# A change to a kernel

A Trainium2 kernel in Tile. Each change is traced through the code before it is run; then its result is given, and at the end why.

## The inputs

From the reference program:

~~~python
D_MODEL = 1024
BATCH = 1
SEQ = 512
DEPTH = 2
CTX_LEN = 256
GRID_W = 64
N_MIXERS = 3
N_MOD = 9
MACARON_WEIGHT = 0.5
D_FF = 256 * ((8 * D_MODEL // 3 + 255) // 256)
NORM_EPS = 1e-6
ROPE_THETA = 10000.0
Q_BLOCK = 128
DA_HEAD_DIM = 64
DA_HEADS = D_MODEL // (2 * DA_HEAD_DIM)
DA_WIDTH = DA_HEADS * 2 * DA_HEAD_DIM
HG_KEY = 128
HG_VAL = 128
HG_HEADS = D_MODEL // HG_VAL
HG_KW = HG_HEADS * HG_KEY
HG_VW = HG_HEADS * HG_VAL
HG_CHUNK = 64
GQA_HEAD_DIM = 128
GQA_Q_HEADS = D_MODEL // GQA_HEAD_DIM
GQA_KV_HEADS = GQA_Q_HEADS // 4
GQA_GROUP = GQA_Q_HEADS // GQA_KV_HEADS
GQA_Q_W = GQA_Q_HEADS * GQA_HEAD_DIM
GQA_KV_W = GQA_KV_HEADS * GQA_HEAD_DIM
N_DA = (DEPTH + N_MIXERS - 1) // N_MIXERS
N_HG = (DEPTH + N_MIXERS - 2) // N_MIXERS
N_GQA = (DEPTH + N_MIXERS - 3) // N_MIXERS
kernel_name = "hybrid_interleaved_dit_block"
_drawn_inputs = setup_inputs
def setup_inputs(seed: int = 0) -> dict:
    key = jax.random.key(seed)
    ks = jax.random.split(key, 24)
    def nrm(k, shape, scale):
        return scale * jax.random.normal(k, shape, jnp.float32)
    def gain(k, shape):
        return 1.0 + 0.02 * jax.random.normal(k, shape, jnp.float32)
    return {
        "x": nrm(ks[0], (BATCH, SEQ, D_MODEL), 1.0),
        "c": nrm(ks[1], (BATCH, D_MODEL), 1.0),
        "ctx": nrm(ks[2], (BATCH, CTX_LEN, D_MODEL), 1.0),
        "c_ctx": nrm(ks[3], (D_MODEL,), 1.0),
        "w_mod": nrm(ks[4], (DEPTH, D_MODEL, N_MOD * D_MODEL), 0.5 * D_MODEL ** -0.5),
        "b_mod": nrm(ks[5], (DEPTH, N_MOD * D_MODEL), 0.01),
        "norm_g": gain(ks[6], (DEPTH, 6, D_MODEL)),
        "ffn_w_in": nrm(ks[7], (DEPTH, 2, D_MODEL, 2 * D_FF), D_MODEL ** -0.5),
        "ffn_w_out": nrm(ks[8], (DEPTH, 2, D_FF, D_MODEL), D_FF ** -0.5),
        "da_w_qkv": nrm(ks[9], (N_DA, D_MODEL, 3 * DA_WIDTH), D_MODEL ** -0.5),
        "da_lambda": nrm(ks[10], (N_DA, 4, DA_HEAD_DIM), 0.1),
        "da_subln": gain(ks[11], (N_DA, 2 * DA_HEAD_DIM)),
        "da_w_o": nrm(ks[12], (N_DA, DA_WIDTH, D_MODEL), DA_WIDTH ** -0.5),
        "hg_w_in": nrm(ks[13], (N_HG, D_MODEL, 3 * HG_KW + 2 * HG_VW), D_MODEL ** -0.5),
        "hg_lower_bound": nrm(ks[14], (2, DEPTH, HG_KW), 0.5),
        "hg_norm": gain(ks[15], (N_HG, HG_VAL)),
        "hg_w_o": nrm(ks[16], (N_HG, HG_VW, D_MODEL), HG_VW ** -0.5),
        "gqa_w_qkv": nrm(ks[17], (N_GQA, D_MODEL, GQA_Q_W + 2 * GQA_KV_W), D_MODEL ** -0.5),
        "gqa_q_norm": gain(ks[18], (N_GQA, GQA_HEAD_DIM)),
        "gqa_k_norm": gain(ks[19], (N_GQA, GQA_HEAD_DIM)),
        "gqa_w_o": nrm(ks[20], (N_GQA, GQA_Q_W, D_MODEL), GQA_Q_W ** -0.5),
    }
def setup_inputs(seed=0):
    import zlib
    import numpy as np
    out = dict(_drawn_inputs(seed))
    spreads = {}
    factors = {'norm_g': 3.425, 'da_subln': 7.79, 'hg_lower_bound': 5.276, 'hg_norm': 8.0}
    for name, (base, spread) in spreads.items():
        noise = np.random.default_rng([zlib.crc32(name.encode()), seed]).standard_normal(out[name].shape)
        drawn = base * np.exp(spread * noise) if base else spread * noise
        out[name] = jnp.asarray(drawn.astype(out[name].dtype))
    for name, factor in factors.items():
        out[name] = (out[name] * factor).astype(out[name].dtype)
    return out
~~~

## The kernel

This version passes the check below. Parts that the changes do not touch are left out, as marked.

~~~python
import bisect
import math
from contextlib import ExitStack
from functools import partial
from itertools import chain
import concourse.bass as bass
import concourse.tile as tile
from concourse import mybir
from concourse._compat import with_exitstack
F32 = mybir.dt.float32
F32R = mybir.dt.float32r
U32 = mybir.dt.uint32
AF = mybir.ActivationFunctionType
ALU = mybir.AluOpType
AX = mybir.AxisListType
PSUM = bass.MemoryType.PSUM
DRAM = bass.MemoryType.DRAM
P = 128
D = 1024
KC = D // P
NLAT = 512
NCTX = 256
NTOK = NLAT + NCTX
LT = NLAT // P
CT = NCTX // P
NT = LT + CT
DFF = 2816
FC = DFF // P
EPS = 1e-6
HEADS = 8
TAIL = 5
NPAIR = HEADS // 2
LAM_INIT = 0.8 - 0.6 * math.exp(-0.3 * 0)
GROUPS = [(0, 1), (1, 3), (4, 3), (7, 3), (10, 3), (13, 3), (16, 3), (19, 3)]
# ... lines 35 to 60 left out
):
    nc = tc.nc
    ctx.enter_context(tc.manual_schedule())
    def pool(name, bufs=1, space=None, side=None):
        kw = {}
        if space is not None:
            kw["space"] = space
        if side is not None:
            kw["side"] = side
        return tc.tile_pool(name=name, bufs=bufs, reuse_waits="tile", **kw)
    dram = ctx.enter_context(tc.tile_pool(name="dram", bufs=1, space=DRAM))
    per = ctx.enter_context(pool("per"))
    rawp = ctx.enter_context(pool("rawp", 3))
    hlp = ctx.enter_context(pool("hlp", 3))
    sm = ctx.enter_context(pool("sm", 4))
    cur = {}
    def tmp(shape, dtype=F32):
        return cur["tmp"].tile(shape, dtype, tag="tmp", name="tmp")
# ... lines 79 to 81 left out
    def ps_mm(shape):
        return mmp.tile(shape, F32, tag="mm", name="mm")
    def ps_tp(shape):
        return tpp.tile(shape, F32, tag="tp", name="tp")
    def ps_gv(shape):
        return gvp.tile(shape, F32, tag="gv", name="gv")
    x_d = dram.tile([NT, P, D], F32, name="x_d")
    gg_d = [dram.tile([2, D], F32, name=f"gg_d{i}") for i in range(6)]
    on_d = [[dram.tile([P, NTOK], F32, name=f"on_d{l}_{h}") for h in range(HEADS)] for l in range(2)]
    st_d = {
        (p, w): dram.tile([4, 2, 2, 32, NTOK], F32, name=f"st_d{p}{w}") for p in range(NPAIR) for w in "qk"
    }
    ident = per.tile([P, P], F32, name="ident")
    ones = per.tile([P, 1], F32, name="ones")
    epsc = per.tile([P, 1], F32, name="epsc")
    halfc = per.tile([P, 1], F32, name="halfc")
    cs = per.tile([P, KC, 2], F32, name="cs")
    pick = per.tile([P, 2, 32], F32, name="pick")
    bm = per.tile([P, 2, 9, KC], F32, name="bm")
    ng = per.tile([P, 2, 6, KC], F32, name="ng")
    modF = per.tile([P, 2, 9, KC, 2], F32, name="modF")
    Af = per.tile([P, 6, KC, 2], F32, name="Af")
    GGf = per.tile([P, 6, 2, KC], F32, name="GGf")
    craw = sm.tile([P, KC, 2], F32, name="craw", bufs=1)
# ... lines 106 to 113 left out
    class Jobs:
        def __init__(self):
            self.jobs = []
            self.pos = {}
            self.loaded = 0
            self.done = 0
            self.raws = {}
            self.res = {}
            self.limit = 0
            self.load_limit = 1 << 30
            self.gates = {}
            self.open = {True}
            self.units = []
        def add(self, key, src, shape, use, gate=None, unit=False):
            self.pos[key] = len(self.jobs)
            if gate is not None:
                self.gates[len(self.jobs)] = gate
            if unit:
                self.units.append(len(self.jobs))
            self.jobs.append((key, src, shape, use))
        def load_to(self, n):
            while self.loaded < min(n, len(self.jobs), self.load_limit):
                key, src, shape, _ = self.jobs[self.loaded]
                r = rawp.tile(shape, F32, tag="raw", name="raw")
                nc.sync.dma_start(out=r, in_=src)
                self.raws[self.loaded] = r
                self.loaded += 1
        def upto(self, n):
            n = min(n, self.limit, len(self.jobs))
            while self.done < n and self.gates.get(self.done, True) in self.open:
                self.load_to(self.done + 1)
                key, _, _, use = self.jobs[self.done]
                self.res[key] = use(self.raws.pop(self.done))
                self.done += 1
                self.load_to(self.done + 3)
        def look(self, key, ahead):
            j = bisect.bisect_right(self.units, self.pos[key]) + ahead - 1
            self.upto(self.units[min(j, len(self.units) - 1)] + 1)
        def need(self, key, ahead=0):
            self.upto(self.pos[key] + 1)
            if ahead:
                self.look(key, ahead)
            return self.res.pop(key)
    J = Jobs()
    def split(dst_hi, dst_lo, src):
        nc.scalar.copy(out=dst_hi, in_=src)
        nc.vector.tensor_tensor(out=dst_lo, in0=src, in1=dst_hi.bitcast(F32), op=ALU.subtract)
    def conv_unit(raw):
        n = raw.shape
        hl = hlp.tile([P, 2] + list(n[1:]), F32R, tag="hl", name="hl")
        split(hl[:, 0], hl[:, 1], raw)
        return hl
    def conv_wo(raw):
        hl = cur["wo"].tile([P, 2, D], F32R, tag="wo", name="wo")
        split(hl[:, 0], hl[:, 1], raw)
        return hl
    def conv_on(l, h):
        def use(raw):
            n = NTOK if l == 0 else NLAT
            o = cur["oT"][:, h] if h < TAIL else cur["fp"].tile([P, 2, NTOK], F32R, tag="a", name="oa", bufs=3)
            split(o[:, 0, :n], o[:, 1, :n], raw)
            return o
        return use
    class Mods:
        def __init__(self):
            self.steps = iter(())
            self.left = 0
            self.loaded = []
            self.queue = []
            self.now = 0
            self.credit = 0.0
            self.busy = False
            self.g = None
# ... lines 187 to 201 left out
        def load(self):
            if self.todo:
# ... lines 204 to 206 left out
                r = pl.tile([P, D], F32, tag=tag, name="mw", bufs={"mr": 2, "a": 3, "wo": 3}[tag])
# ... lines 208 to 231 left out
        def chunks(self):
            for (l, part) in self.parts:
                nm = 1 if l == 1 and part >= 5 else 2
                for h in range(2):
                    while self.busy:
                        yield False
                    acc = cur["fp"].tile([P, 2, 512], F32, tag="acc", name="acc", bufs=1)
# ... lines 239 to 256 left out
        def after(self, n, fn):
            self.queue.append((self.now + n, fn))
# ... lines 259 to 278 left out
        def evac(self, g):
            self.ge = tmp([P, 256])
            nc.vector.tensor_copy(self.ge, g[:, 0:256])
# ... lines 282 to 305 left out
        def gains(self, g, si):
            nc.tensor.transpose(g[0:16, 0:128], GGf[:, si].rearrange("p m c -> p (m c)"), ident)
            gt = sm.tile([16, P], F32, tag="gt", name="gt", bufs=1)
            nc.vector.tensor_copy(gt, g[0:16, 0:128])
            nc.gpsimd.dma_start(out=gg_d[si].rearrange("m (c p) -> (m c) p", p=P), in_=gt)
            self.g = None
        def pace(self, slots):
            self.credit = min(self.credit + self.left / max(slots, 1), 2.5)
            self.burst = 1
            while self.credit >= 1.0 and next(self.steps, False):
                self.credit -= 1.0
                self.burst += 1
        def due(self):
            self.now += 1
            ready = [f for n, f in self.queue if n <= self.now]
            self.queue = [e for e in self.queue if e[0] > self.now]
            for f in ready:
                f()
    M = Mods()
    def load_gg(si):
        g = []
        for m in range(2):
            g.append(cur["mr"].tile([P, D], F32, tag="mr", name="gg"))
            nc.gpsimd.dma_start(out=g[m], in_=gg_d[si][m:m + 1, :].to_broadcast([P, D]))
        return g
    def rstd_of(src, halves=False):
        junk = tmp([P, D])
        ms = sm.tile([P, 1], F32, tag="ms", name="ms")
        parts = [slice(0, 512), slice(512, D)] if halves else [slice(0, D)]
        for i, sl in enumerate(parts):
            acc = ms if i == 0 else sm.tile([P, 1], F32, tag="ms2", name="ms2", bufs=2)
# ... lines 337 to 339 left out
        r = sm.tile([P, 1], F32, tag="rs", name="rs")
        nc.gpsimd.tensor_tensor(out=r, in0=ms, in1=epsc, op=ALU.add)
        nc.gpsimd.tensor_tensor(out=r, in0=r, in1=halfc, op=ALU.pow)
        return r
    class Ticker:
        def __init__(self):
            self.gen = None
            self.acc = 0.0
            self.every = 1.0
            self.now = 0.0
            self.due = []
        def later(self, delay, fn):
            self.due.append((self.now + delay, fn))
            self.due.sort(key=lambda e: e[0])
        def __call__(self, cost):
            self.now += cost
            while self.due and self.due[0][0] <= self.now:
                self.due.pop(0)[1]()
            self.acc += cost
            while self.acc >= self.every:
                self.acc -= self.every
                if self.gen is not None and next(self.gen, self) is self:
                    self.gen = None
        def finish(self):
            while self.due:
                self.due.pop(0)[1]()
            if self.gen is not None:
                for _ in self.gen:
                    pass
            self.gen = None
    class Events:
        def __init__(self, events, scale=1):
            self.events = sorted(((i * scale, f) for i, f in events), key=lambda e: e[0])
            self.n = 0
        def __call__(self, cost=None):
            self.n += 1
            while self.events and (cost is None or self.events[0][0] <= self.n):
                self.events.pop(0)[1]()
    class Boundary:
        def __init__(self, si, y, xt, gg, nxt, nt, last=False, spill=False):
            self.si, self.y, self.xt, self.gg, self.nxt, self.nt = si, y, xt, gg, nxt, nt
            self.last, self.spill = last, spill
            self.r = {}
            self.r2 = {}
            self.yg = {}
            self.hT = None
            self.units = 0
            self.rest = {}
            self.look = {}
        def stage_a(self, t):
            y = self.y
            self.r[t] = rstd_of(y[:, t], self.last and t == self.nt - 1)
            self.yg[t] = tmp([P, D])
            nc.vector.tensor_tensor(out=self.yg[t], in0=y[:, t], in1=self.gg[0 if t < LT else 1], op=ALU.mult)
        def stage_b(self, t):
            yg, xt = self.yg[t], self.xt
            halves = self.last and t == self.nt - 1
            for sl in [slice(0, 512), slice(512, D)] if halves else [slice(0, D)]:
                nc.vector.scalar_tensor_tensor(
                    out=xt[:, t, sl], in0=yg[:, sl], scalar=self.r[t], in1=xt[:, t, sl], op0=ALU.mult, op1=ALU.add)
                if self.last:
                    nc.sync.dma_start(out=out[t * P:(t + 1) * P, sl], in_=xt[:, t, sl])
        def stage_n(self, t):
            self.r2[t] = rstd_of(self.xt[:, t])
            if self.spill:
                nc.scalar.dma_start(out=x_d[t], in_=self.xt[:, t])
        def stage_c(self, t):
            nc.scalar.activation(out=self.y[:, t], in_=self.xt[:, t], func=AF.Copy, scale=self.r2[t])
        def tail(self, emit_tile, extra={}):
            n = self.nt
            A, Bs, N, C = self.stage_a, self.stage_b, self.stage_n, self.stage_c
            for t in range(n):
                end = t == n - 1
                ev = list(extra.get(t, ()))
                if t >= 1:
                    ev.append((3, lambda t=t: A(t - 1)))
                if t >= 2:
                    ev.append((1, lambda t=t: Bs(t - 2)))
                if t >= 2 and not self.last:
                    ev.append((7, lambda t=t: N(t - 2)))
                if t >= 3 and not self.last and not (end and n == NT):
                    ev.append((2, lambda t=t: C(t - 3)))
                if end and n == LT and not self.last:
                    ev.append((8, lambda: Bs(n - 2)))
                if end and n == NT:
                    ev += [(0, lambda: self.advance(1)), (5, lambda: self.advance(2))]
                emit_tile(t, Events(ev, 2 if end and self.last else 1), end and self.last)
            if self.last:
                Bs(n - 2)
                A(n - 1)
                Bs(n - 1)
            elif n == NT:
                self.advance(3)
                Bs(4)
                C(2)
                C(3)
                A(5)
                self.rest = {1: [(N, 4), (Bs, 5)], 2: [(C, 4)], 3: [(N, 5)], 4: [(C, 5)]}
            else:
                C(1)
                N(2)
                self.advance(1)
                A(3)
                self.advance(2)
                C(2)
                self.rest = {-1: [(Bs, 3)], 0: [(N, 3)], 1: [(C, 3)]}
        def advance(self, n):
            if self.hT is None:
                self.hT = new_hT()
            hT = self.hT
            l, s = divmod(self.nxt, 3)
            while self.units < min(n, 2 * self.nt):
                b, k2 = divmod(self.units, 4)
                self.units += 1
# ... lines 454 to 470 left out
        def stream(self, mm):
            self.advance(2)
            self.flush(-1)
            for j in range(2 * self.nt):
                self.advance(j + self.look.get(j, 3))
                mm(j // 4, (2 * (j % 4), 2 * (j % 4) + 1))
                self.flush(j)
        def flush(self, j):
            for f, t in self.rest.get(j, ()):
                f(t)
    def new_hT():
        return per.tile([P, KC, 2, NTOK], F32R, tag="hT", name="hT")
    PASSES = ((0, 0), (0, 1), (1, 0))
    def mm_k(ps_ap, w, mv, k, nk=KC):
        for i, (a, b) in enumerate(PASSES):
            nc.tensor.matmul(
                out=ps_ap, lhsT=w[a], rhs=mv[b],
                start=(k == 0 and i == 0), stop=(k == nk - 1 and i == 2))
    def proj_banks(blocks, tick=None):
        for k in range(KC):
            for i, (u, v) in enumerate(PASSES):
                for w, ps, hT, a, b in blocks:
                    nc.tensor.matmul(out=ps, lhsT=w[:, u, k], rhs=hT[:, k, v, a:b],
                                     start=(k == 0 and i == 0), stop=(k == KC - 1 and i == 2))
            if tick:
                tick(3 * sum(e[4] - e[3] for e in blocks) / 2400.0)
    def proj(w, hT, pt, a, b, tick=None):
        for k in range(KC):
            mm_k(pt, (w[:, 0, k], w[:, 1, k]), (hT[:, k, 0, a:b], hT[:, k, 1, a:b]), k)
            if tick:
                tick(3 * (b - a) / 2400.0)
    limits = {}
    def unit_src(ap, k=KC):
        return ap.rearrange("p (k f) -> p k f", k=k)
    def add_ffn(l, i):
        for c in range(FC):
            for gu in range(2):
                J.add(("w", l, i, c, gu), unit_src(w_in[l, i, c, gu]), [P, KC, P], conv_unit, unit=True)
            J.add(("wo", l, i, c), w_out[l, i, c * P:(c + 1) * P, :], [P, D], conv_wo,
                  gate=(l, i, [c0 for c0, n in GROUPS if c0 <= c < c0 + n][0]))
        limits["ffn", l, i] = len(J.jobs) + 3
    add_ffn(0, 0)
    for p in range(NPAIR):
        for w in range(2):
            for ab in range(2):
                J.add(("dqk", p, w, ab), unit_src(da_qk[p, w, ab]), [P, KC, P], conv_unit, unit=True)
        for kh in range(2):
            J.add(("dv", p, kh), unit_src(da_v[p, kh], 4), [P, 4, 256], conv_unit, unit=True)
    def add_o(l, tag, wsrc):
        n = NTOK if l == 0 else NLAT
        def on(h):
            J.add((tag + "on", h), on_d[l][h][:, :n], [P, n], conv_on(l, h))
        def wo(h):
            J.add((tag + "wo", h), wsrc[h * P:(h + 1) * P, :], [P, D], conv_unit if h < TAIL else conv_wo, unit=h < TAIL)
        for h in range(TAIL):
            on(h)
            wo(h)
        limits[tag + "o"] = len(J.jobs)
        for h in range(TAIL, HEADS):
            wo(h)
        for h in range(TAIL, HEADS):
            on(h)
    limits["da"] = len(J.jobs)
    add_o(0, "d", da_wo)
    limits["dao2"] = len(J.jobs) + 3
    add_ffn(0, 1)
    add_ffn(1, 0)
    for h in range(HEADS):
        if h % 2 == 0:
            for kh in range(2):
                J.add(("hi", h // 2, kh), unit_src(hg_i[h // 2, kh], 4), [P, 4, 256], conv_unit, unit=True)
        for kd in range(4):
            J.add(("hw", h, kd), unit_src(hg_w[h, kd]), [P, KC, P], conv_unit, unit=True)
    limits["hg"] = len(J.jobs)
    add_o(1, "h", hg_wo)
    limits["hgo2"] = len(J.jobs) + 3
    add_ffn(1, 1)
    def out_tile(t, aT, wos, y, firstg, tick=None, small=False):
        n = len(aT)
        po = None if small else ps_mm([P, D])
        for half in ((0,), (1,)) if small else ((0, 1),):
            if small:
                po = ps_tp([P, 512])
            for ci in range(n):
                for pi, (u, v) in enumerate(PASSES):
                    for hh in half:
                        nc.tensor.matmul(
                            out=po if small else po[:, hh * 512:(hh + 1) * 512],
                            lhsT=aT[ci][:, u, t * P:(t + 1) * P],
                            rhs=wos[ci][:, v, hh * 512:(hh + 1) * 512],
                            start=(ci == 0 and pi == 0), stop=(ci == n - 1 and pi == 2))
                    if tick:
                        tick(0.214 * len(half))
            if isinstance(tick, Events) and half[-1] == 1:
                tick()
            sl = slice(half[0] * 512, (half[-1] + 1) * 512)
            dst = y[:, t, sl]
            src = po if small else po[:, sl]
            if firstg and small:
                nc.scalar.copy(out=dst, in_=src)
            elif firstg:
                nc.vector.tensor_copy(dst, src)
            else:
                nc.vector.tensor_tensor(out=dst, in0=dst, in1=src, op=ALU.add)
    def ffn(l, i, fp, xt, B0, nt, nxt, mods, last=False, spill=False):
        si = 3 * l + 2 * i
        width = nt * P
        y = None
        gg = None
        pend = None
        hT = None
        slots = 2 * FC - 5
        def halves(ap):
            return ap.rearrange("p (b c) -> p b c", b=2)[:, :, 0:NTOK // 2]
        def chunk(w, ps):
            if nt == LT:
                proj(w, hT, ps, 0, NLAT)
            else:
                proj_banks([(w, ps[:, b], hT, 384 * b, 384 * b + 384) for b in range(2)])
        def flat(ap, like):
            return ap[:, :width].rearrange("p (b c) -> p b c", b=2) if len(like.shape) == 3 else ap[:, :width]
        J.open.add((l, i, 0))
        for gi, (c0, gn) in enumerate(GROUPS):
            aT = []
            wos = []
            for c in range(c0, c0 + gn):
                pg = ps_mm([P, D])
                pu = None
                pgv = pg[:, :width] if c == 0 or nt == LT else halves(pg)
                if c == 0:
                    pu = ps_mm([P, D])
                    wg = J.need(("w", l, i, c, 0))
                    ws = []
                    def fetch(_):
                        ws.append(J.need(("w", l, i, c, 1)))
                    if B0.gg is None:
                        B0.rest[-1] = [(fetch, 0)]
                    else:
                        fetch(0)
                    def part(w, ps, b, ks):
                        sl = slice(256 * b, 256 * b + 256)
                        for k in ks:
                            mm_k(ps[:, sl], (w[:, 0, k], w[:, 1, k]), (B0.hT[:, k, 0, sl], B0.hT[:, k, 1, sl]), k)
                    late = []
                    def mm(b, ks):
                        part(wg, pg, b, ks)
                        if late:
                            part(ws[0], pu, *late.pop())
                        late.append((b, ks))
                        if b == 1 and ks[0] == 0 and mods:
                            M.start(mods, [(cur["mr"], "mr")] * 2)
                        if b == nt // 2 - 1 and ks[0] == 4:
                            J.look(("w", l, i, c, 1), 1)
# ... lines 624 to 652 left out
                a = fp.tile([P, 2, NTOK], F32R, tag="a", name="a", bufs=3)
                split(a[:, 0, :width], a[:, 1, :width], sg[:, :width])
                if c == FC - 2:
                    assert not M.left
                    gg = load_gg(si)
                aT.append(a)
                wos.append(J.need(("wo", l, i, c)))
            pend = (aT, wos, gi == 0)
        assert not M.queue
        J.upto(limits["ffn", l, i])
        B = Boundary(si, y, xt, gg, nxt, nt, last, spill)
        B.tail(lambda t, T, small: out_tile(t, aT, wos, y, False, T, small))
        return B
    def open_ffn(st, i):
        cur["tmp"] = st.enter_context(pool(f"tmp{i}", 4))
        cur["mr"] = st.enter_context(pool(f"mr{i}", 2))
        cur["wo"] = st.enter_context(pool(f"wo{i}", 3))
        cur["fp"] = st.enter_context(pool(f"ffn{i}"))
        return cur["fp"]
    def y_tile():
        return cur["y"].tile([P, NT, D], F32, tag="y", name="y")
    with ExitStack() as st:
        cur["y"] = st.enter_context(pool("y0", 1, side="right"))
        fp = open_ffn(st, 0)
        y0 = y_tile()
        xt = fp.tile([P, NT, D], F32, tag="x", name="xt")
        B0 = Boundary(None, y0, xt, None, 0, NT)
        def load_x(t):
            src = x[t * P:(t + 1) * P, :] if t < LT else xc[(t - LT) * P:(t - LT + 1) * P, :]
            nc.sync.dma_start(out=xt[:, t], in_=src)
# ... lines 683 to 688 left out
        N_, C_ = B0.stage_n, B0.stage_c
        for t in range(2):
            load_x(t)
            N_(t)
            C_(t)
        M.start([(0, 0), (0, 1)], [(cur["mr"], "mr")] * 2 + [(fp, "a")] * 3 + [(cur["wo"], "wo")] * 3, wide)
        J.limit = limits["ffn", 0, 0]
        J.load_to(2)
        for t in range(2, NT):
# ... lines 698 to 700 left out
        B = ffn(0, 0, fp, xt, B0, NT, 1, [(0, q) for q in range(2, 8)], spill=True)
        first = (ps_mm([P, D]), ps_mm([P, D]))
        wu = [J.need(("dqk", 0, 0, ab)) for ab in range(2)]
        def part(ab, b, ks):
            sl = slice(256 * b, 256 * b + 256)
            for k in ks:
                mm_k(first[ab][:, sl], (wu[ab][:, 0, k], wu[ab][:, 1, k]), (B.hT[:, k, 0, sl], B.hT[:, k, 1, sl]), k)
        late = []
        def mm_first(b, ks):
            part(0, b, ks)
            if late:
                part(1, *late.pop())
            late.append((b, ks))
        B.stream(mm_first)
        part(1, *late.pop())
        hT = B.hT
    def o_groups(tag, groups, ykey, nt, tick):
        y = cur[ykey]
        got = {}
        def fetch(h):
            got[h] = (J.need((tag + "on", h)), J.need((tag + "wo", h)))
        for h in groups[0]:
            fetch(h)
        for gi, hs in enumerate(groups):
            aT = [got[h][0] for h in hs]
            wos = [got[h][1] for h in hs]
            nxt = list(groups[gi + 1]) if gi + 1 < len(groups) else []
            room = 3 - len(hs)
            for t in range(nt):
                out_tile(t, aT, wos, y, gi == 0, tick, True)
                if nxt and room and t % 2 == 0:
                    fetch(nxt.pop(0))
                    room -= 1
                if t == nt - 1:
                    for h in nxt:
                        fetch(h)
                yield
    lamN = per.tile([P, 1], F32, name="lamN")
    sub8 = per.tile([P, 1], F32, name="sub8")
    lbv = per.tile([P, 2, HEADS], F32, name="lbv")
    oml = per.tile([P, 2, HEADS], F32, name="oml")
    hgn = per.tile([P, 1], F32, name="hgn")
    y_st = ExitStack()
    with ExitStack() as st:
        dp = st.enter_context(pool("da"))
        pst = ExitStack()
        pp = pst.enter_context(pool("dproj"))
        J.limit = limits["da"]
        J.load_limit = limits["do"]
        CSt = pp.tile([P, 2, NLAT], F32, name="CSt")
        nc.sync.dma_start(out=CSt, in_=rope_cs)
        lp = pp.tile([P, 4, 64], F32, tag="rt", name="lp", bufs=2)
# ... lines 753 to 755 left out
        lb = pp.tile([P, 2, 2, HEADS], F32, tag="rt", name="lb", bufs=2)
        nc.sync.dma_start(out=lb, in_=hg_lb)
        lq = sm.tile([P, 2, 64], F32, tag="gt", name="lq", bufs=1)
        lv = lp.rearrange("p (a two) b -> p a two b", two=2)
        nc.vector.tensor_tensor(out=lq, in0=lv[:, :, 0], in1=lv[:, :, 1], op=ALU.mult)
        ls = sm.tile([P, 2], F32, tag="ls", name="ls", bufs=1)
        nc.vector.reduce_sum(out=ls, in_=lq, axis=AX.X)
        le = sm.tile([P, 2], F32, tag="le", name="le", bufs=1)
# ... lines 764 to 767 left out
        lm = sm.tile([P, 2, HEADS], F32, tag="lm", name="lm", bufs=1)
# ... lines 769 to 780 left out
        def load_stack(p, hh):
            st_ = dp.tile([P, 5, NTOK], F32R, tag="stk", name="stk", bufs=2)
            q, k = st_d[p, "q"], st_d[p, "k"]
            def ld(half, c, src):
                nc.sync.dma_start(out=st_[64 * half:64 * half + 64, c].bitcast(F32),
                                  in_=src.rearrange("a i t -> (a i) t"))
# ... lines 787 to 797 left out
        def work():
            if fin and next(fin[0], 1) == 1:
                fin.pop(0)
        def drain():
            J.load_limit = 1 << 30
            J.load_to(J.done + 3)
            while fin:
                work()
                yield
                yield
        def attn(p, vh):
# ... lines 809 to 812 left out
            def scores_softmax(hh, t, between):
                n = NTOK if t < LT else NCTX
                st_ = stk[p, hh]
                if t == 0:
                    s0s[hh] = sm.tile([P, NT], F32, tag="s0", name="s0", bufs=3)
                s1 = sm.tile([P, 1], F32, tag="s1", name="s1")
# ... lines 819 to 830 left out
                for m in range(2):
                    nm = sm.tile([P, 1], F32, tag="nm", name="nm")
# ... lines 833 to 836 left out
                for m in range(2):
                    pt = dp.tile([P, NTOK], F32, tag=f"p{m}", name="pt", bufs=2 - m)
# ... lines 839 to 843 left out
            def combine(hh, t):
                pts, s1, n = state[hh, t]
                rc = sm.tile([P, 1], F32, tag="rc", name="rc")
                nc.vector.reciprocal(out=rc, in_=s1)
                c1 = sm.tile([P, 1], F32, tag="c1", name="c1")
                nc.vector.scalar_tensor_tensor(out=c1, in0=rc, scalar=s0s[hh][:, t:t + 1], in1=lamN, op0=ALU.mult, op1=ALU.mult)
                nc.vector.scalar_tensor_tensor(
                    out=pts[0][:, :n], in0=pts[1][:, :n], scalar=c1, in1=pts[0][:, :n], op0=ALU.mult, op1=ALU.add)
            def transp(hh, t):
                pts, _, n = state.pop((hh, t))
                nk = n // P
                if t % 2 == 0:
                    aTs[hh, t // 2] = dp.tile([P, NT, 2, 256], F32R, tag="aT", name="aT", bufs=2)
# ... lines 857 to 867 left out
                def lo():
                    for o, i0, i1 in parts:
                        nc.vector.tensor_tensor(out=o, in0=i0, in1=i1, op=ALU.subtract)
                return lo
            ofs = {}
            def av(hh, b):
                aT = aTs.pop((hh, b))
                ot = gv[:, 0]
                ks = list(range(NT)) if b < 2 else [LT, LT + 1]
                for n_, kk in enumerate(ks):
                    for i_, (u, v) in enumerate(PASSES):
                        nc.tensor.matmul(
                            out=ot, lhsT=vh[hh][:, kk, u], rhs=aT[:, n_, v],
                            start=(n_ == 0 and i_ == 0), stop=(n_ == len(ks) - 1 and i_ == 2))
                if b == 0:
                    ofs[hh] = dp.tile([P, NTOK], F32, tag="of", name="of", bufs=2)
                nc.scalar.copy(out=ofs[hh][:, b * 256:b * 256 + 256], in_=ot)
            def finish(hh):
                of = ofs.pop(hh)
                s0 = s0s.pop(hh)
                r = sm.tile([P, NT], F32, tag="r2", name="r2", bufs=2)
                e = sm.tile([P, NT], F32, tag="e2", name="e2", bufs=2)
                nc.vector.scalar_tensor_tensor(out=e, in0=s0, scalar=EPS, in1=s0, op0=ALU.mult, op1=ALU.mult)
                sq = dp.tile([P, NTOK], F32, tag="sq", name="sq", bufs=1)
# ... lines 892 to 912 left out
                def between():
                    return transp(h1, t1) if idx else (lambda: None)
# ... lines 915 to 933 left out
        def need_spread(key, ahead):
            u = J.need(key)
            for i in range(ahead):
                if T.gen is None:
                    T.later(1.0 + 3.0 * i, lambda i=i: J.look(key, i + 1))
                else:
                    splits.append(lambda i=i: J.look(key, i + 1))
            return u
# ... lines 942 to 945 left out
        T = Ticker()
        for p in range(NPAIR):
            T.every = 45.5 / 42
            for wi, w in enumerate("qk"):
                ab_t = None
                qs = 0.125 if w == "q" else 1.0
                for ab in range(2):
                    if p == 0 and wi == 0:
                        if ab_t is None:
                            ab_t = pp.tile([P, 2, NTOK], F32, tag="ab", name="ab_t")
                        nc.scalar.activation(out=ab_t[:, ab], in_=first[ab][:, 0:NTOK], func=AF.Copy, scale=qs)
                        continue
                    u = need_spread(("dqk", p, wi, ab), 2)
                    for (a0, a1) in ((0, NLAT), (NLAT, NTOK)):
                        pl = ps_tp([P, 512])
                        proj(u, hT, pl[:, 0:a1 - a0], a0, a1, T)
                        if ab_t is None:
                            ab_t = pp.tile([P, 2, NTOK], F32, tag="ab", name="ab_t")
                        nc.scalar.activation(out=ab_t[:, ab, a0:a1], in_=pl[:, 0:a1 - a0], func=AF.Copy, scale=qs)
                hl = pp.tile([P, 2, 2, NTOK], F32R, tag="qkhl", name="qkhl")
                def rotated(ab, t1, hl=hl):
                    split(hl[:, 0, ab, 0:NLAT], hl[:, 1, ab, 0:NLAT], t1)
                def stored(ab_t=ab_t, hl=hl, w=w, p=p):
                    split(hl[:, 0, :, NLAT:], hl[:, 1, :, NLAT:], ab_t[:, :, NLAT:])
                    for j in range(4):
                        nc.sync.dma_start(out=st_d[p, w][j].rearrange("v a i t -> i (v a) t"),
                                          in_=hl[32 * j:32 * j + 32].rearrange("p v a t -> p (v a) t").bitcast(F32))
                    if w == "k":
                        load_stack(p, 0)
                def rotate(ab, ab_t=ab_t):
                    t1 = pp.tile([P, NLAT], F32, tag="rt", name="t1", bufs=2)
                    t2 = pp.tile([P, NLAT], F32, tag="rt", name="t2", bufs=2)
                    nc.gpsimd.tensor_tensor(out=t1, in0=ab_t[:, 0, 0:NLAT], in1=CSt[:, ab], op=ALU.mult)
                    nc.gpsimd.tensor_tensor(out=t2, in0=ab_t[:, 1, 0:NLAT], in1=CSt[:, 1 - ab], op=ALU.mult)
                    nc.gpsimd.tensor_tensor(out=t1, in0=t1, in1=t2, op=ALU.subtract if ab == 0 else ALU.add)
                    return t1
                def first_half(t1, hl=hl, rotate=rotate, rotated=rotated):
                    rotated(0, t1, hl)
                    t1 = rotate(1)
                    def second_half(hl=hl, rotated=rotated, stored=stored):
                        rotated(1, t1, hl)
                        stored()
                    T.later(2.5, second_half)
                t1 = rotate(0)
                T.later(2.4, lambda t1=t1, f=first_half: f(t1))
            vh = [dp.tile([P, NT, 2, P], F32R, tag="vh", name="vh", bufs=3) for _ in range(2)]
            wv = [J.need(("dv", p, 0)), need_spread(("dv", p, 1), 1)]
            for t2_ in range(NT // 2):
                pv = ps_tp([P, 2, 256])
                for tt in range(2):
                    t = 2 * t2_ + tt
                    for k in range(KC):
                        wk = wv[k // 4][:, :, k % 4]
                        for i_, (a, b) in enumerate(PASSES):
                            nc.tensor.matmul(out=pv[:, tt], lhsT=hT[:, k, a, t * P:(t + 1) * P], rhs=wk[:, b],
                                             start=(k == 0 and i_ == 0), stop=(k == KC - 1 and i_ == 2))
                        T(0.32)
                for hh in range(2):
# ... lines 1004 to 1009 left out
        pst.close()
        cur["y"] = y_st.enter_context(pool("y1", 1, side="right"))
        y = y_tile()
        cur["yo"] = y
        cur["oT"] = new_hT()
        J.limit = limits["do"]
        T.every = 41.0 / 56
        outs = o_groups("d", [(0,), (1, 2), (3, 4)], "yo", NT, T)
        while T.gen is not None and next(outs, outs) is not outs:
            pass
        T.finish()
    def mixer_tail(l, tag, si, nt, nxt, fp, xp, outs):
        J.load_limit = 1 << 30
        J.limit = limits[("da", "hg")[l] + "o2"]
        wos = []
        for h in range(TAIL, HEADS):
            wos.append(J.need((tag + "wo", h)))
            next(outs, None)
        for _ in outs:
            pass
        aT = [J.need((tag + "on", h)) for h in range(TAIL, HEADS)]
        gg = load_gg(si)
        for t in range(nt):
            nc.sync.dma_start(out=xp[:, t], in_=x_d[t])
        B = Boundary(si, cur["yo"], xp, gg, nxt, nt)
        first = J.pos["w", l, 1, 0, 0]
        extra = {1: [(5, lambda: J.upto(first + 1))], 2: [(5, lambda: J.upto(first + 2))]}
        B.tail(lambda t, T, small: out_tile(t, aT, wos, cur["yo"], False, T, small), extra)
        return B
    with ExitStack() as st:
        fp = open_ffn(st, 1)
        xp = fp.tile([P, NT, D], F32, tag="x", name="xp")
        B = mixer_tail(0, "d", 1, NT, 2, fp, xp, outs)
        J.limit = limits["ffn", 0, 1]
        B = ffn(0, 1, fp, xp, B, NT, 3, [(0, 8)] + [(1, q) for q in range(0, 3)])
        J.limit = limits["ffn", 1, 0]
        B = ffn(1, 0, fp, xp, B, NT, 4, [(1, q) for q in range(3, 9)], spill=True)
        vfirst = (ps_mm([P, 4, 256]), ps_mm([P, 4, 256]))
        wv = [J.need(("hi", 0, 0)), J.need(("hi", 0, 1))]
        def part(j, b, ks):
            t = 2 * b + j
            for k in ks:
                mm_k(vfirst[j][:, b], (B.hT[:, k, 0, t * P:(t + 1) * P], B.hT[:, k, 1, t * P:(t + 1) * P]),
                     (wv[k // 4][:, 0, k % 4], wv[k // 4][:, 1, k % 4]), k)
# ... lines 1054 to 1058 left out
    with ExitStack() as st:
        hp = st.enter_context(pool("hg"))
        J.limit = limits["hg"]
        J.load_limit = limits["ho"]
        mk = hp.tile([P, 7, P], U32, name="mk")
        nc.sync.dma_start(out=mk, in_=lmask)
        def blk(ap, L):
            return ap.rearrange("p (n two l) -> p n two l", two=2, l=L)
        def scan(h, F, Kt, qv, gs, v2):
            hh = h % 2
            Qt = hp.tile([P, 2, NLAT], F32, tag="Qt", name="Qt", bufs=1)
            kd = hp.tile([P, NLAT], F32, tag="kd", name="kd", bufs=1)
            for d in range(2):
                nc.vector.tensor_tensor(out=Qt[:, d], in0=qv, in1=F[:, d, 0:NLAT], op=ALU.mult)
            nc.vector.tensor_tensor(out=kd, in0=Kt[:, 0, 0:NLAT], in1=Kt[:, 1, 0:NLAT], op=ALU.add)
            diag = hp.tile([P, LT, P], F32, tag="att", name="att", bufs=1)
            packs = {}
            def pack(lev):
                L = 1 << (lev - 1)
                Kp = hp.tile([P, NLAT], F32, tag="Kp", name="Kp", bufs=2)
                Qp = hp.tile([P, NLAT], F32, tag="Qp", name="Qp", bufs=2)
                for d in range(2):
                    nc.scalar.copy(out=blk(Kp, L)[:, :, d], in_=blk(Kt[:, d, 0:NLAT], L)[:, :, d])
                    nc.scalar.copy(out=blk(Qp, L)[:, :, 1 - d], in_=blk(Qt[:, d], L)[:, :, 1 - d])
                packs[lev] = (Kp, Qp)
            Ts = [F]
            def muls(lev):
                L = 1 << (lev - 1)
                T = Ts[-1]
# ... lines 1088 to 1098 left out
                Tn = hp.tile([P, 2, nk], F32, tag=f"T{lev % 2}", name="Tn", bufs=1)
                Tv = T.rearrange("p d (n two) -> p d n two", two=2)
                nc.vector.tensor_tensor(out=Tn, in0=Tv[:, :, :, 0], in1=Tv[:, :, :, 1], op=ALU.mult)
                Ts.append(Tn)
            pack(1)
            yield
# ... lines 1105 to 1122 left out
            kt_ = hp.tile([P, 10, P], F32, tag="kt_", name="kt_", bufs=1)
            S = hp.tile([P, 2, LT, P], F32, tag="S", name="S", bufs=1)
            walk = [(LT, LT + 1, 0, 1, 2), (LT + 1, LT, 3, 2, 1)]
            seq = [(d, i) for i in range(5) for d in range(2)]
            for b in (range(0, 8), range(8, 10)):
                pa = ps_mm([P, len(b), P])
                for n in b:
                    d, i = seq[n]
                    s = walk[d][i]
                    nc.tensor.transpose(pa[:, n - b[0]], Kt[:, d, s * P:(s + 1) * P], ident)
                for n0 in range(0, len(b), 4):
                    n1 = min(n0 + 4, len(b))
                    nc.scalar.copy(out=kt_[:, b[0] + n0:b[0] + n1], in_=pa[:, n0:n1])
                yield
            for b in (range(0, 8), range(8, 10)):
                pa = ps_mm([P, len(b), P])
                for n in b:
                    d, i = seq[n]
# ... lines 1141 to 1156 left out
            for t in (0, 3, 1, 2):
                sl = slice(t * P, (t + 1) * P)
                nc.tensor.matmul(out=ot[:, sl], lhsT=v2[:, t, hh * P:(hh + 1) * P], rhs=diag[:, t], start=True, stop=False)
                nc.tensor.matmul(out=ot[:, sl], lhsT=S[:, 0, t], rhs=Qt[:, 0, sl], start=False, stop=False)
                nc.tensor.matmul(out=ot[:, sl], lhsT=S[:, 1, LT - 1 - t], rhs=Qt[:, 1, sl], start=False, stop=True)
            of = hp.tile([P, NLAT], F32, tag="of", name="of", bufs=1)
            nc.scalar.copy(out=of, in_=ot)
            sq = hp.tile([P, NLAT], F32, tag="sq", name="sq", bufs=1)
            nc.scalar.activation(out=sq, in_=of, func=AF.Square)
            yield
            if h == HEADS - 1:
                J.load_limit = 1 << 30
                J.load_to(J.done + 3)
# ... lines 1170 to 1172 left out
            r = sm.tile([P, LT], F32, tag="r4", name="r4")
# ... lines 1174 to 1176 left out
            yield
            nb_ = ps_gv([P, 512])
            for j in range(LT):
                nc.tensor.matmul(out=nb_[:, j * P:(j + 1) * P], lhsT=r[:, j:j + 1].to_broadcast([P, P]), rhs=ident,
                                 start=True, stop=True)
            nc.vector.scalar_tensor_tensor(out=of, in0=of, scalar=hgn, in1=nb_, op0=ALU.mult, op1=ALU.mult)
            nc.vector.tensor_tensor(out=of, in0=of, in1=gs, op=ALU.mult)
            nc.gpsimd.dma_start(out=on_d[1][h][:, 0:NLAT], in_=of)
            yield
        T = Ticker()
        v2 = None
        for h in range(HEADS):
            T.every = (29.0 + (15 if h % 2 == 0 else 0)) / 17
            if h % 2 == 0:
                v2n = hp.tile([P, NT, 256], F32, tag="v2", name="v2", bufs=2)
                if h == 0:
                    for j in range(2):
                        nc.scalar.copy(out=v2n.rearrange("p (b j) n -> p j b n", j=2)[:, j], in_=vfirst[j][:, 0:3])
                else:
                    wv = [J.need(("hi", h // 2, 0), 1), J.need(("hi", h // 2, 1), 1)]
                    for t2_ in range(NT // 2):
                        pv = ps_tp([P, 2, 256])
                        for tt in range(2):
                            t = 2 * t2_ + tt
                            for k in range(KC):
                                wk = wv[k // 4][:, :, k % 4]
                                for i_, (a, b) in enumerate(PASSES):
                                    nc.tensor.matmul(out=pv[:, tt], lhsT=hT[:, k, a, t * P:(t + 1) * P], rhs=wk[:, b],
                                                     start=(k == 0 and i_ == 0), stop=(k == KC - 1 and i_ == 2))
                                T(0.32)
                        nc.scalar.copy(out=v2n[:, 2 * t2_:2 * t2_ + 2], in_=pv)
            F = hp.tile([P, 2, NTOK], F32, tag="F", name="F", bufs=2)
            Kt = hp.tile([P, 2, NTOK], F32, tag="Kt", name="Kt", bufs=2)
            qv = hp.tile([P, NLAT], F32, tag="qv", name="qv", bufs=2)
            gs = hp.tile([P, NLAT], F32, tag="gs", name="gs", bufs=2)
            for kd_ in range(4):
                u = J.need(("hw", h, kd_), 2)
                pl = ps_tp([P, 512])
                if kd_ < 2:
                    pc = ps_tp([P, 512])
                    proj_banks(((u, pl[:, 0:384], hT, 0, 384), (u, pc[:, 0:384], hT, 384, NTOK)), T)
                    nc.scalar.activation(out=F[:, kd_, 0:384], in_=pl[:, 0:384], func=AF.Sigmoid)
                    nc.scalar.activation(out=F[:, kd_, 384:], in_=pc[:, 0:384], func=AF.Sigmoid)
                    nc.vector.tensor_scalar(out=F[:, kd_], in0=F[:, kd_], scalar1=oml[:, kd_, h:h + 1],
                                            scalar2=lbv[:, kd_, h:h + 1], op0=ALU.mult, op1=ALU.add)
                    nc.vector.tensor_scalar(out=Kt[:, kd_], in0=F[:, kd_], scalar1=-1.0, scalar2=1.0,
                                            op0=ALU.mult, op1=ALU.add)
                else:
                    proj(u, hT, pl, 0, NLAT, T)
                    dst = qv if kd_ == 2 else gs
                    nc.scalar.activation(out=dst, in_=pl, func=AF.Sigmoid)
                    nc.vector.tensor_tensor(out=dst, in0=dst, in1=pl, op=ALU.mult)
# ... lines 1229 to 1231 left out
            T.gen = scan(h, F, Kt, qv, gs, v2)
        cur["y"] = y_st.enter_context(pool("y2", 1, side="right"))
        cur["yo"] = y_tile()
        cur["oT"] = new_hT()
        J.limit = limits["ho"]
        T.every = 0.8
        outs = o_groups("h", [(0,), (1, 2), (3, 4)], "yo", LT, T)
        while T.gen is not None and next(outs, outs) is not outs:
            pass
        T.finish()
    with ExitStack() as st:
        fp = open_ffn(st, 2)
        xp = fp.tile([P, NT, D], F32, tag="x", name="xp")
        B = mixer_tail(1, "h", 4, LT, 5, fp, xp, outs)
        J.limit = limits["ffn", 1, 1]
        ffn(1, 1, fp, xp, B, LT, None, [], last=True)
    y_st.close()
def _layout(inputs):
# ... lines 1250 to 1267 left out
    a["da_wo"] = f["da_w_o"][0]
    hw = f["hg_w_in"][0].reshape(KC, P, 5, HEADS, P)
    a["hg_w"] = hw[:, :, [1, 2, 0, 4]].transpose(3, 2, 1, 0, 4).reshape(HEADS, 4, P, KC * P)
    a["hg_i"] = (hw[:, :, 3].reshape(2, 4, P, NPAIR, 256).transpose(3, 0, 2, 1, 4).reshape(NPAIR, 2, P, 1024))
    a["hg_lb"] = f["hg_lower_bound"].reshape(2, 2, HEADS, P).transpose(3, 0, 1, 2)
    a["hg_ng"] = f["hg_norm"].reshape(P, 1)
    a["hg_wo"] = f["hg_w_o"][0]
# ... lines 1275 to 1277 left out
    col = np.tile(np.arange(64, dtype=np.float32), NLAT // 64)
    ang = np.concatenate([r[:, None] * inv, col[:, None] * inv], axis=-1).astype(np.float32)
    co = np.tile(np.cos(ang.astype(np.float64)).astype(np.float32).T, (4, 1))
    si = np.tile(np.sin(ang.astype(np.float64)).astype(np.float32).T, (4, 1))
# ... lines 1282 to 1289 left out
_INS = ["x", "xc", "cT", "w_mod", "bmT", "ngT", "w_in", "w_out", "da_qk", "da_v", "da_lam", "da_sub", "da_wo",
        "hg_w", "hg_i", "hg_lb", "hg_ng", "hg_wo", "rope_cs", "eye", "lmask"]
def kernel(**inputs):
# ... lines 1293 to 1300 left out
    for name in _INS:
        arr = lay[name]
        arrays[f"in_{name}_dram"] = arr
        args.append(nc.dram_tensor(f"in_{name}_dram", arr.shape, _mybir.dt.from_np(arr.dtype), kind="ExternalInput").ap())
    o = nc.dram_tensor("out_0_dram", (NLAT, D), _mybir.dt.from_np(_np.dtype("float32")), kind="ExternalOutput").ap()
# ... lines 1306 to 1310 left out
~~~

## The check

Each version is built for the chip and then run in the instruction-level simulator with its race detector on. The run must end, and the outputs must be finite and agree with the reference within bounds. A version can fail by a data race, a semaphore race, a deadlock, NaN or inf, wrong values, a read of memory that it has not written, or a refusal by the build. The simulator fills memory that was never written with NaN and refuses most reads of bytes that still belong to an earlier tile. Tile gives a tile its slot at its first write; tiles of one tag take their slots in the order in which the code first writes them, while other ready work may be reordered; a deadlock over slots is found when the kernel is built.

## Change 1, to the kernel above

~~~diff
--- before.py
+++ after.py
@@ -405,6 +405,27 @@
                 nc.scalar.dma_start(out=x_d[t], in_=self.xt[:, t])
         def stage_c(self, t):
             nc.scalar.activation(out=self.y[:, t], in_=self.xt[:, t], func=AF.Copy, scale=self.r2[t])
+        def tail_short(self, emit_tile, more, extra):
+            A, Bs, N, C, adv = self.stage_a, self.stage_b, self.stage_n, self.stage_c, self.advance
+            emit_tile(0, Events(extra[0]), False)
+            emit_tile(1, Events(extra[1] + [(3, lambda: A(0))]), False)
+            A(1)
+            Bs(0)
+            more()
+            N(0)
+            Bs(1)
+            more()
+            C(0)
+            N(1)
+            emit_tile(2, Events([(3, lambda: C(1)), (9, lambda: adv(1))]), False)
+            emit_tile(3, Events([(1, lambda: adv(2)), (3, lambda: A(2)), (4, lambda: adv(3)), (7, lambda: adv(4)),
+                                 (8, lambda: Bs(2))]), False)
+            A(3)
+            N(2)
+            Bs(3)
+            C(2)
+            N(3)
+            C(3)
         def tail(self, emit_tile, extra={}):
             n = self.nt
             A, Bs, N, C = self.stage_a, self.stage_b, self.stage_n, self.stage_c
@@ -522,14 +543,21 @@
             J.add((tag + "on", h), on_d[l][h][:, :n], [P, n], conv_on(l, h))
         def wo(h):
             J.add((tag + "wo", h), wsrc[h * P:(h + 1) * P, :], [P, D], conv_unit if h < TAIL else conv_wo, unit=h < TAIL)
-        for h in range(TAIL):
+        if l == 0:
+            for h in range(TAIL):
+                on(h)
+                wo(h)
+            limits[tag + "o"] = len(J.jobs)
+            for h in range(TAIL, HEADS):
+                wo(h)
+            for h in range(TAIL, HEADS):
+                on(h)
+            return
+        for h in range(HEADS):
+            wo(h)
             on(h)
-            wo(h)
-        limits[tag + "o"] = len(J.jobs)
-        for h in range(TAIL, HEADS):
-            wo(h)
-        for h in range(TAIL, HEADS):
-            on(h)
+            if h == TAIL - 1:
+                limits[tag + "o"] = len(J.jobs)
     limits["da"] = len(J.jobs)
     add_o(0, "d", da_wo)
     limits["dao2"] = len(J.jobs) + 3
@@ -539,7 +567,7 @@
         if h % 2 == 0:
             for kh in range(2):
                 J.add(("hi", h // 2, kh), unit_src(hg_i[h // 2, kh], 4), [P, 4, 256], conv_unit, unit=True)
-        for kd in range(4):
+        for kd in (0, 2, 1, 3):
             J.add(("hw", h, kd), unit_src(hg_w[h, kd]), [P, KC, P], conv_unit, unit=True)
     limits["hg"] = len(J.jobs)
     add_o(1, "h", hg_wo)
@@ -719,6 +747,7 @@
         got = {}
         def fetch(h):
             got[h] = (J.need((tag + "on", h)), J.need((tag + "wo", h)))
+        cur["left"] = len(groups) * nt
         for h in groups[0]:
             fetch(h)
         for gi, hs in enumerate(groups):
@@ -734,6 +763,7 @@
                 if t == nt - 1:
                     for h in nxt:
                         fetch(h)
+                cur["left"] -= 1
                 yield
     lamN = per.tile([P, 1], F32, name="lamN")
     sub8 = per.tile([P, 1], F32, name="sub8")
@@ -1022,17 +1052,31 @@
         J.load_limit = 1 << 30
         J.limit = limits[("da", "hg")[l] + "o2"]
         wos = []
-        for h in range(TAIL, HEADS):
-            wos.append(J.need((tag + "wo", h)))
-            next(outs, None)
-        for _ in outs:
-            pass
-        aT = [J.need((tag + "on", h)) for h in range(TAIL, HEADS)]
+        aT = []
+        if l == 0:
+            for h in range(TAIL, HEADS):
+                wos.append(J.need((tag + "wo", h)))
+                next(outs, None)
+            for _ in outs:
+                pass
+            aT = [J.need((tag + "on", h)) for h in range(TAIL, HEADS)]
+        else:
+            for h in range(TAIL, HEADS):
+                while h == HEADS - 1 and cur["left"] > 2:
+                    next(outs)
+                wos.append(J.need((tag + "wo", h)))
+                if cur["left"] > 2:
+                    next(outs)
+                aT.append(J.need((tag + "on", h)))
         gg = load_gg(si)
         for t in range(nt):
             nc.sync.dma_start(out=xp[:, t], in_=x_d[t])
         B = Boundary(si, cur["yo"], xp, gg, nxt, nt)
         first = J.pos["w", l, 1, 0, 0]
+        if l == 1:
+            B.tail_short(lambda t, T, small: out_tile(t, aT, wos, cur["yo"], False, T, small), lambda: next(outs, None),
+                         {0: [(5, lambda: J.upto(first + 1))], 1: [(7, lambda: J.upto(first + 2))]})
+            return B
         extra = {1: [(5, lambda: J.upto(first + 1))], 2: [(5, lambda: J.upto(first + 2))]}
         B.tail(lambda t, T, small: out_tile(t, aT, wos, cur["yo"], False, T, small), extra)
         return B
@@ -1186,7 +1230,9 @@
         T = Ticker()
         v2 = None
         for h in range(HEADS):
-            T.every = (29.0 + (15 if h % 2 == 0 else 0)) / 17
+            T.every = (26.0 + (15 if h % 2 == 0 else 0)) / 17
+            if h == HEADS - 1:
+                J.limit += 1
             if h % 2 == 0:
                 v2n = hp.tile([P, NT, 256], F32, tag="v2", name="v2", bufs=2)
                 if h == 0:
@@ -1209,7 +1255,7 @@
             Kt = hp.tile([P, 2, NTOK], F32, tag="Kt", name="Kt", bufs=2)
             qv = hp.tile([P, NLAT], F32, tag="qv", name="qv", bufs=2)
             gs = hp.tile([P, NLAT], F32, tag="gs", name="gs", bufs=2)
-            for kd_ in range(4):
+            for kd_ in (0, 2, 1, 3):
                 u = J.need(("hw", h, kd_), 2)
                 pl = ps_tp([P, 512])
                 if kd_ < 2:
~~~

### Trace

1. Hunks in the diff's order.
 - `tail_short`: a new stage order for the four-tile boundary after the second mixer. It touches `y`, `xt`, tag `tmp` and the small tags `ms`/`rs`, and calls `more()` twice.
 - `add_o`: for l=1 the jobs run `wo(h)`, `on(h)` for h=0..7. `limits["ho"]` is taken after h=4.
 - `hw` jobs: order 0, 2, 1, 3.
 - `o_groups`: `cur["left"]` counts the remaining tiles.
 - `mixer_tail`: for l=1, up to two `outs` tiles are left undone and handed to `tail_short` as `more`. Two look-ahead calls become `extra` events.
 - Scan loop: `T.every` uses 26.0, `J.limit += 1` at h=7, and `kd_` runs 0, 2, 1, 3.

2. Job order in `add_o`. Does `fetch` still find its results? It calls `J.need(on)` first. `upto(pos+1)` then also converts the preceding `wo`, whose result stays in `res` until `J.need(wo)` pops it. Ten jobs precede `limits["ho"]`, as before. This closes.

3. Are `on_d[1][h]` loads emitted before the stores? At h=7, `J.limit` rises by one, so `wo(0)` can be converted, and the loads reach on0, wo1, on1. Those heads belong to scans 0 and 1, and the generator at that point is scan 6. In scan 7 `J.load_limit = 1 << 30` comes with `done <= limits["ho"]`, so `load_to(J.done + 3)` reaches at most wo5, on5, wo6. on7 is the sixth job after "ho", and its load needs `done` at ho+3, which only `mixer_tail` allows, after `T.finish()`. No early read here.

4. `hl` slots at head 7. `hlp` has 3 buffers. `need(hw(7,1), 2)` reaches hw(7,3) and wo0: three tiles. `need(hw(7,3), 2)` would reach wo1, but the limit is hg+1. The `hw` jobs and the `kd_` loop use the same order, and `hg_w[h, kd]` is still keyed by kd. F, Kt, qv and gs have distinct tags. Lines 1229 to 1231 are not shown. Nothing on the printed lines goes wrong.

5. `cur["left"]`. `T.gen = scan(7)` is not None, so `next(outs)` runs and sets it to 3*4 = 12. A group-0 tile costs 2*3*0.214 = 1.28 and a two-head tile 2.57. At `T.every = 0.8`, about 17 scan steps (the divisor in the head pacing; part of `scan` is left out) need about 13.6, which is four tiles of group 0 and three or four of group 1. About 4 or 5 remain. Exhausting all 12 would need about 32 steps. In `mixer_tail`, h=5 and h=6 take one tile each while `left > 2`, and h=7 runs `while ... cur["left"] > 2`. The loop ends with `left` = 2, that is t=2 and t=3 of group (3,4).

6. Values in `tail_short`. The two `more()` calls finish group (3,4) for t=2,3 before `emit_tile(2)` and `emit_tile(3)` add heads 5 to 7. Each tile gets all eight heads before its `A`. `Bs(t)` follows `A(t)`, `N(t)` follows `Bs(t)` and `C(t)` follows `N(t)` for every t. C(1) fires at tick 3, before adv(1) at tick 9. The arithmetic is complete. In tag `rs`, A(2) takes the slot of r[0], whose reader Bs(0) is already issued.

7. Slots across the postponed tiles. Which buffers do the two pending `outs` tiles still read? They need `cur["oT"][:, 3]`, `[:, 4]` and the weights wo3 and wo4. `conv_unit if h < TAIL` puts those two in tag `hl` of `rawp`'s sibling `hlp`, 3 buffers. Heads 5 to 7 use tags `wo` and `a`, three each, so they do not collide.

8. Who takes `hl` next? `first = J.pos["w", l, 1, 0, 0]` equals ho+6, and `limits["hgo2"]` is ho+9, so both extra events are within the limit. `small` is False, so `out_tile` with n=3 ticks 9 times per tile.
 - `emit_tile(0)`, tick 5: `J.upto(first + 1)` converts w(1,1,0,0) into the third slot, last held by wo2, whose group (1,2) is done.
 - `emit_tile(1)`, tick 7: `J.upto(first + 2)` converts w(1,1,0,1). The three slots now hold wo3, wo4 and w(1,1,0,0). The last is needed later by `ffn`.
 So this fourth tile needs the slot of wo3 or wo4. Both are read by the matmuls of `more()`, which the code issues after `emit_tile(1)`, up to t=3's second half.

9. Can those matmuls go first? The `split` of w(1,1,0,1) puts a ScalarE copy and a VectorE subtract in their streams ahead of everything later; ScalarE and VectorE queues are strict FIFO by the Trainium skill. `tc.manual_schedule()` is entered, so code order is taken as queue order. PE would run `more()` t=2, both halves into `tp`, then t=3. Evacuation of each `tp` tile is `nc.vector.tensor_tensor(out=dst, in0=dst, in1=src, op=ALU.add)`, behind the blocked subtract.

10. Would `tp` be deep enough to let PE finish without evacuation? The four halves would need four banks. The Trainium skill gives 8 banks of 2 KiB per partition. `ps_mm([P, D])` takes two banks, and `ffn` holds `pg` and `pu` at once, so `mm` needs at least 4 banks. `gv` needs at least one. At most 3 remain for `tp`, if these pools are open together (their opening lines are left out). The second half of t=3 then waits for VectorE, VectorE waits for ScalarE's copy, and that copy waits for wo3's release, which needs that same half. The cycle closes.

11. Was this cycle absent before? `for _ in outs: pass` drained all tiles of group (3,4) before `B.tail`, so wo3 and wo4 had no later readers when the two units were converted. The changed branch removes that drain for l=1, and nothing in `tail_short` puts the `more()` calls before the second look-ahead.

12. Weighing. Values, job order, DRAM loads and small tags hold on the printed lines. The one fault is the fourth live `hl` tile in a three-slot tag, met as soon as slots are assigned, provided that scan 7 leaves at least one `outs` tile, which step 5 makes likely. Since a tile's release depends on all its readers, the forecast is a deadlock over slots found at the build rather than an overwrite.

Verdict before the run: it deadlocks (chance of passing: 11 in 100).

### Result

The version deadlocked.

~~~text
DeadlockException: Deadlock detected!
Tile hl_21755 (needed by I-21756, InstTensorCopy from kernel.py::159) is waiting for a slot of tag 'hl' (without tag= or offset=, a tile's tag is its name) of pool 'hlp' (bufs=3); all of that tag's slots are held by hl_21502, hl_21614, hl_21718.
Tile tp_21805 (needed by I-21806, InstMatmult from kernel.py::585) is waiting for a slot of tag 'tp' (without tag= or offset=, a tile's tag is its name) of pool 'ps_tp' (bufs=3); all of that tag's slots are held by tp_21774, tp_21782, tp_21797.
Tile raw_21758 (needed by I-21759, InstDMACopy from kernel.py::138) is waiting for a slot of tag 'raw' (without tag= or offset=, a tile's tag is its name) of pool 'rawp' (bufs=3); all of that tag's slots are held by raw_21692, raw_21697, raw_21721.
If the tiles on a line above must be live at the same time, raise bufs= for their tag or give some of them another tag.
  line 1352, in kernel: with _tile.TileContext(nc) as tc:
~~~

## Trying a fix

Step 8, with 9 and 10: hl_21755 is w(1,1,0,1); hl_21502, hl_21614 and hl_21718 are wo3, wo4 and w(1,1,0,0). tp_21805 is the fourth postponed half, against bufs=3. The second look-ahead must follow both `more()` calls; tile 2 keeps it overlapped.

~~~diff
--- before.py
+++ after.py
@@ -418,5 +418,5 @@
             C(0)
             N(1)
-            emit_tile(2, Events([(3, lambda: C(1)), (9, lambda: adv(1))]), False)
+            emit_tile(2, Events(extra[2] + [(3, lambda: C(1)), (9, lambda: adv(1))]), False)
             emit_tile(3, Events([(1, lambda: adv(2)), (3, lambda: A(2)), (4, lambda: adv(3)), (7, lambda: adv(4)),
                                  (8, lambda: Bs(2))]), False)
@@ -1076,5 +1076,5 @@
         if l == 1:
             B.tail_short(lambda t, T, small: out_tile(t, aT, wos, cur["yo"], False, T, small), lambda: next(outs, None),
-                         {0: [(5, lambda: J.upto(first + 1))], 1: [(7, lambda: J.upto(first + 2))]})
+                         {0: [(5, lambda: J.upto(first + 1))], 1: [], 2: [(5, lambda: J.upto(first + 2))]})
             return B
         extra = {1: [(5, lambda: J.upto(first + 1))], 2: [(5, lambda: J.upto(first + 2))]}
~~~

At tick 5 of `emit_tile(2)` the last readers of wo3 and wo4 and all four `tp` evacuations are already issued, so the split can take a freed `hl` slot. `first + 2` is ho+8, within the limit ho+9, and `ffn` still asks for that unit later. The `rs` and `tmp` slots count out. What remains is a fault in the never-reached end of the kernel, such as the `hT` slot handed from `oT`, or in the left-out body of `advance`. Chance of passing: 87 in 100.

The patched version passed the check.

The run confirms that the order holds in the simulator; the patched version was not run on a chip. That `hl_21502` and `hl_21614` are wo3 and wo4 follows from the job order, in which they are the last two units of tag `hl` before w(1,1,0,0). The fix's sentence that the second look-ahead "must follow both `more()` calls" is too strict: after the first call only two halves are still to come, and they fit in the three `tp` slots. The patch cures the fault. It gives up the conversion under tile 1: the second look-ahead is back at tick 5 of tile 2, where it was before the change.

## Why change 1 failed

The deciding rule is that a tag has only its `bufs` slots, and that a slot is freed only after its tile's last reader. Here those last readers, and the evacuations they need, came in the code after the allocation that had to wait for them. In the original kernel `for _ in outs: pass` drained those readers before `B.tail`.

On a chip. The build stops while the instructions are being ordered, so no program exists and nothing reaches a chip.

The trace in hindsight. The trace's verdict was right. Step 8 decided it by counting three live tiles in three slots; steps 9 and 10 closed the cycle.

Step 1 is false in "Two look-ahead calls become `extra` events": they already were, at tiles 1 and 2. The change moves them to tiles 0 and 1. Step 11 leaves this move out too, though it rightly notes that no `more()` call comes before the second look-ahead. The patched version takes back only the move of the second one.

Step 5 guessed 17 scan steps from a divisor, with part of `scan` left out. Step 10 bounded `tp` at 3 without its opening line. The result settles bufs=3 for `tp` and fits two postponed tiles. Step 12 is too weak in "at least one `outs` tile": by the cycle of step 10, one postponed tile has only two halves, which fit in three `tp` slots, so the cycle needs both tiles.

To carry over. When a change postpones work that reads tiles of a small tag, count the tiles still awaiting a reader at each later look-ahead that allocates from that tag. Where an allocation exceeds `bufs`, check that the last reader of the tile whose slot it takes, with the evacuations that reader needs, can run without anything queued behind the waiting write. Issuing them before the allocation is the simple way to be sure of it.
